# A change to a kernel

A Trainium2 kernel in raw Bass. Each change is traced through the code before it is run; then its result is given, and at the end why.

## The inputs

From the reference program:

~~~python
D_MODEL = 2048
BATCH = 1
SEQ = 256
DEPTH = 1
GRID_W = 64
N_MIXERS = 3
NORM_EPS = 1e-6
NEG_INF = -1e30
DA_HEADS = 8
DA_HEAD_DIM = 128
DA_WIDTH = DA_HEADS * 2 * DA_HEAD_DIM
DA_Q_BLOCK = 128
GLA_HEADS = 4
GLA_KEY_DIM = D_MODEL // 2
GLA_VAL_DIM = D_MODEL
GLA_DK = GLA_KEY_DIM // GLA_HEADS
GLA_DV = GLA_VAL_DIM // GLA_HEADS
GLA_GATE_RANK = 16
GLA_TAU = 16.0
GLA_CHUNK = 64
NA_HEADS = 64
NA_HEAD_DIM = 32
NA_WIDTH = NA_HEADS * NA_HEAD_DIM
NA_ROWS = 8
NA_COLS = 16
MOE_GROUPS = 4
MOE_EXPERTS_PER_GROUP = 8
MOE_EXPERTS = MOE_GROUPS * MOE_EXPERTS_PER_GROUP
MOE_TOP_K = 2
MOE_D_FF = 512
MOE_BLOCK = 128
kernel_name = "hybrid_diffattn_gla_natten_hmoe_encoder"
~~~

The reference program's inputs, by name, type and shape:

~~~text
x: float32 [1, 256, 2048]
c: float32 [1, 2048]
ada_w: float32 [1, 2048, 12288]
ada_b: float32 [1, 12288]
norm1_g: float32 [1, 2048]
norm2_g: float32 [1, 2048]
router_g_w: float32 [1, 2048, 4]
router_g_b: float32 [1, 4]
router_e_w: float32 [1, 2048, 32]
router_e_b: float32 [1, 32]
moe_w_gu: float32 [1, 32, 2048, 1024]
moe_w_d: float32 [1, 32, 512, 2048]
da_w_in: float32 [1, 2048, 6144]
da_w_out: float32 [1, 2048, 2048]
da_lam_q1: float32 [1, 128]
da_lam_k1: float32 [1, 128]
da_lam_q2: float32 [1, 128]
da_lam_k2: float32 [1, 128]
da_subln_g: float32 [1, 256]
gla_w_in: float32 [0, 2048, 6176]
gla_gate_w2_f: float32 [0, 16, 1024]
gla_gate_b_f: float32 [0, 1024]
gla_gate_w2_b: float32 [0, 16, 1024]
gla_gate_b_b: float32 [0, 1024]
gla_norm_g: float32 [0, 512]
gla_w_out: float32 [0, 2048, 2048]
na_w_in: float32 [0, 2048, 6144]
na_rpb: float32 [0, 64, 15, 31]
na_w_out: float32 [0, 2048, 2048]
final_g: float32 [2048]
~~~

## The kernel

This version passes the check below. Parts that the changes do not touch are left out, as marked.

~~~python
import math
from contextlib import ExitStack
import concourse.bass as bass
from concourse import mybir
P = 128
T = 256
TT = T // P
D = 2048
KT = D // P
HEADS, HD = 8, 128
VD = 2 * HD
EXPERTS, GROUPS, PER_GROUP = 32, 4, 8
FF = 512
FT = FF // P
SLOTS = 32
QUAD = 4
MAIN = EXPERTS // QUAD
EXTRA = 16
ITEMS = EXPERTS + EXTRA
# ... lines 20 to 30 left out
BIG = 1e30
class Chain:
    def __init__(self, engine, sem):
        self.engine, self.sem, self.base, self.n = engine, sem, 0, 0
    def link(self, ins):
        self.n += 1
        ins.then_inc(self.sem, 1)
        self.engine.wait_ge(self.sem, self.base + self.n)
    def start_loop(self, turn, per_turn):
        self.before, self.per_turn = self.base + self.n, per_turn
# ... lines 41 to 44 left out
def encoder_layer(nc, x, c, ada_w, ada_b, norm1_g, norm2_g, router_g_w, router_g_b, router_e_w, router_e_b,
# ... lines 46 to 48 left out
    ALU, ACT, AX = mybir.AluOpType, mybir.ActivationFunctionType, mybir.AxisListType
    X = AX.X
    ctx = ExitStack()
    with ctx:
# ... lines 53 to 64 left out
        before = sb("before", [P, P])
# ... lines 66 to 68 left out
        mod = sb("mod", [P, 96])
        a1 = sb("a1", [P, KT])
        a2 = sb("a2", [P, KT])
        silu_c = sb("silu_c", [P, KT])
        router_w = sb("router_w", [P, KT, GROUPS + EXPERTS])
        router_b = sb("router_b", [P, GROUPS + EXPERTS])
        slot_no = sb("slot_no", [P, SLOTS])
# ... lines 76 to 86 left out
        x_items = ada_ring[:, 2, :].rearrange("p (k s) -> p k s", k=KT)
        diag = ada_ring[:, 3, :].rearrange("p (k s) -> p k s", k=KT)
        gate1 = ada_ring[:, 2, :]
        def carve(start, *shape):
            n = math.prod(shape)
            v = arena[:, start:start + n]
            if len(shape) == 2:
                v = v.rearrange("p (a b) -> p a b", a=shape[0])
            if len(shape) == 3:
                v = v.rearrange("p (a b c) -> p a b c", a=shape[0], b=shape[1])
            return v
        q_t = carve(0, 2, 2, T)
        k_t = carve(1024, 2, 2, T)
        v_tok = carve(2048, 2, TT, VD)
        prob = carve(3072, TT, 2, T)
        prob_t = carve(4096, TT, TT, P)
        neg_dist = carve(4608, TT, T)
        o_norm = carve(5120, TT, VD)
        acc = carve(5632, 2, ADA_BLK)
        acc_more = carve(0, 2, ADA_BLK)
        acc_turn, acc_turn_last = region_a[:, 7 * ADA_BLK:], carve(4608, ADA_BLK)
        x_nat = held[:].rearrange("p (a d) -> p a d", a=TT)
        raw_vecs, raw_adab = o_norm[:, 0, 0:P], o_norm[:, 1, 0:P]
        raw_quads = carve(3072, RUN * P)
        o_items = carve(0, D)
        gate2 = carve(2048, D)
        sel = carve(4096, TT, QUAD, SLOTS)
        sel_w = carve(4352, TT, QUAD, SLOTS)
        sel_t = carve(4608, TT, P)
        hid_s = [carve(4864 + 128 * i, P) for i in range(4)]
        hid_t = carve(5376, FT, SLOTS)
        y_tmp = carve(5504, TT, T)
        rank1 = carve(6016, TT, ITEMS)
# ... lines 120 to 132 stand in the diff
        bias_part = arena[:, 6080:6116]
        extra_i = sb("extra_i", [P, EXTRA + 1], i32)
        psum = ctx.enter_context(nc.psum_tensor("psum", [P, 8, 512], f32))
        B_Q, B_K, B_V, B_S, B_AT, B_O, B_MOD = 0, 1, 2, 3, 5, 6, 7
        EARLY = ((0, 0), (0, 1), (1, 2), (0, 2), (1, 0), (1, 1))
        STEPS = ((0, 2), (2, 4), (4, 8), (8, 12), (12, 16))
        SHIFTED = (1, 2, 4, 6, 8)
# ... lines 140 to 146 stand in the diff
        PAIR_BANK = (B_AT, B_O, B_MOD, B_S)
        PAIR_AFTER = (3, 4, 4, 5)
        GATE1_BANK = (B_V, B_S, B_S + 1, B_MOD)
        B_G, B_GU, B_HT, B_D = 0, 4, 5, 6
        C_G, N1_G, F_G, SUB_G, LAM = 0, 16, 32, 48, 50
        QUAD_B, N2_QUAD = 2 * KT, 4 * KT
        SH1, SC1, G1, SH2, SC2, G2 = (KT * i for i in range(6))
        ssq, rstd = stat[:, 0:2], stat[:, 2:4]
        neg_max = stat[:, 4:8].rearrange("p (a b) -> p a b", a=2)
        den = stat[:, 8:12].rearrange("p (a b) -> p a b", a=2)
        rden = stat[:, 12:16].rearrange("p (a b) -> p a b", a=2)
        neg_lam = stat[:, 16:17]
        lam_tmp = stat[:, 17:21]
        osq, omid = stat[:, 21:23], stat[:, 23:25]
        ssq8 = stat[:, 26:42].rearrange("p (a b) -> p a b", a=2)
        w_loaded = [sem(f"w_loaded{i}") for i in range(RING)]
        spare_loaded = [sem(f"spare_loaded{i}") for i in range(len(SPARE))]
        half_loaded = sem("half_loaded")
        w_used = sem("w_used")
        early_loaded = [sem(f"early_loaded{i}") for i in range(6)]
        pair_loaded = [sem(f"pair_loaded{i}") for i in range(6)]
        early_done, part_done, part_kept, rest_done, rest_ready = map(
            sem, ("early_done", "part_done", "part_kept", "rest_done", "rest_ready"))
        ada_loaded = [sem(f"ada_loaded{i}") for i in range(ADA_CH)]
        ada_used = sem("ada_used")
        vecs_loaded, x_loaded, router_loaded, x_again = map(sem, ("vecs_loaded", "x_loaded", "router_loaded",
# ... lines 173 to 199 left out
        shifted, route_exp, assigned, ranked, tables_ready = map(
            sem, ("shifted", "route_exp", "assigned", "ranked", "tables_ready"))
        selw_ready, counted = sem("selw_ready"), sem("counted")
        sel_ready, selt_done, selt_copied, gathered, items_ready = map(
            sem, ("sel_ready", "selt_done", "selt_copied", "gathered", "items_ready"))
# ... lines 205 to 220 left out
        def early_cols(j):
            return slice(D * j, D * j + 2 * VD)
        def pair_cols(j):
            return slice(2 * VD + D * j, 4 * VD + D * j)
# ... lines 225 to 250 left out
        SECOND_GU, FIRST_DOWN, SECOND_DOWN = 4, 8, 10
        SCALED = 1024
        def last_block(q):
            s, at = moe_slot(None, SECOND_DOWN + q // 2), D * (q % 2)
            return ring[:, s, at:at + D].rearrange("p (k n) -> p k n", k=FT)
# ... lines 256 to 260 left out
        def load_spare(queue, i):
            m, j = SPARE[i]
            for half, dst in enumerate(spare_halves[i]):
                queue.dma_start(dst.rearrange("p (j x) -> p j x", j=1), w_gu(m)[:, j:j + 1, D * half:D * (half + 1)])\
# ... lines 265 to 280 left out
        def _(sp):
# ... lines 282 to 318 left out
            for kk in range(RUN):
                sp.dma_start(by_quad[:, kk, :, 0:GROUPS],
                             router_g_w[0].rearrange("(j p kk) n -> p kk j n", p=P, kk=RUN)[:, kk, :, :])\
                    .then_inc(router_loaded, 16)
                sp.dma_start(by_quad[:, kk, :, GROUPS:],
                             router_e_w[0].rearrange("(j p kk) n -> p kk j n", p=P, kk=RUN)[:, kk, :, :])\
                    .then_inc(router_loaded, 16)
            sp.dma_start(router_b[:, 0:GROUPS], router_g_b[0:1, :].to_broadcast([P, GROUPS])).then_inc(router_loaded, 16)
            sp.dma_start(router_b[:, GROUPS:],
                         router_e_b[0:1, :].to_broadcast([P, EXPERTS])).then_inc(router_loaded, 16)
# ... lines 329 to 340 left out
            def load_item(m, e, parts=range(RING), first=0):
                gu, dn = w_gu(e), w_d(e)
                for turn, j in enumerate(parts, first):
# ... lines 344 to 350 left out
                    elif j < 4:
# ... lines 352 to 367 left out
            with sp.If(extra_groups > 0):
                with sp.Fori(0, EXTRA // QUAD) as g:
                    with sp.If(g < extra_groups):
                        for j in range(QUAD):
                            e = sp.value_load(extra_i[0:1, bass.ds(g * QUAD + j, 1)], min_val=0, max_val=EXPERTS - 1)
# ... lines 373 to 375 left out
            with sp.Fori(QUAD, EXPERTS - 2) as e:
                load_item(extra_groups * QUAD + e, e)
            m = extra_groups * QUAD + (EXPERTS - 2)
            load_item(m, EXPERTS - 2, parts=range(4))
            load_item(m, EXPERTS - 1, parts=range(4), first=SECOND_GU)
            load_item(m, EXPERTS - 2, parts=(4, 5), first=FIRST_DOWN)
            dn = moe_w_d[0, EXPERTS - 1, :, :].rearrange("(j p kk) n -> p j kk n", p=P, kk=2)
            for q in range(4):
                sp.wait_ge(w_used, slot_free(m, SECOND_DOWN + q // 2))
                dst = last_block(q).rearrange("p (j kk) n -> p j kk n", kk=2)
                for j in range(2):
                    sp.dma_start(dst[:, j, :, :], dn[:, j, :, 512 * q:512 * (q + 1)]).then_inc(last_loaded[q], 16)
# ... lines 388 to 399 left out
        def _(gp):
# ... lines 401 to 408 left out
            nc.gpsimd.iota(slot_no[:], pattern=[[1, SLOTS]], base=1, channel_multiplier=0,
# ... lines 410 to 412 left out
            def load_ada(b, col, halves=False):
                for j in range(ADA_CH):
# ... lines 415 to 417 left out
                    dst = ada_ring[:, j, :].rearrange("p (k n) -> p k n", k=4)
                    for i in range(ADA_BLK // n):
                        gp.dma_start(dst[:, :, n * i:n * (i + 1)],
# ... lines 421 to 431 left out
            nc.gpsimd.tensor_tensor(diag, ident[:].unsqueeze(1).to_broadcast([P, KT, P]),
                                    mod[:, G1:G1 + KT].unsqueeze(2).to_broadcast([P, KT, P]), ALU.mult)\
# ... lines 434 to 436 left out
            nc.gpsimd.tensor_tensor(diag, ident[:].unsqueeze(1).to_broadcast([P, KT, P]),
                                    mod[:, G2:G2 + KT].unsqueeze(2).to_broadcast([P, KT, P]), ALU.mult)\
                .then_inc(diag_ready, 1)
            gp.wait_ge(gate_spread, 8)
            nc.gpsimd.tensor_tensor(diag, ident[:].unsqueeze(1).to_broadcast([P, KT, P]),
                                    vcols[:, F_G:F_G + KT].unsqueeze(2).to_broadcast([P, KT, P]), ALU.mult)\
# ... lines 443 to 445 left out
            for q in range(3):
                cols = slice(512 * q, 512 * (q + 1))
                gp.wait_ge(y_added, extra_groups * 8 + (8 * (MAIN - 1) + TT * q + TT))
                nc.gpsimd.tensor_tensor(x_res[:, :, cols], y_acc[:, :, cols],
                                        final_gain[:, cols].unsqueeze(1).to_broadcast([P, TT, 512]), ALU.mult)\
                    .then_inc(part_gained, 1)
        @block.tensor
        def _(pe):
# ... lines 454 to 486 left out
            for r in range(8):
# ... lines 488 to 491 left out
                for k in (2 * r, 2 * r + 1):
                    for a in range(TT):
                        at = (k % 2) * T + a * P
                        last = nc.tensor.transpose(psum[:, r % 4, at:at + P], x_tok[:, a, P * k:P * (k + 1)], ident[:])
                last.then_inc(x_transposed, 1)
            def scores(h, par):
                if h < 2:
                    pe.wait_ge(qkv_ready, 3 * h + 3)
                elif h < 4:
# ... lines 501 to 512 left out
            def transpose_probs(h):
# ... lines 514 to 517 left out
                for a in range(TT):
                    pe.wait_ge(a_ready, h * 2 + (a + 1))
                    for kk in range(TT):
                        at = (TT * a + kk) * P
                        last = nc.tensor.transpose(psum[:, B_AT, at:at + P], prob[:, a, 0, P * kk:P * (kk + 1)],
# ... lines 523 to 535 left out
            def transpose_out(h):
                for a in range(TT):
                    pe.wait_ge(o_normed, h * 2 + (a + 1))
                    for half in range(2):
                        at = half * T + a * P
                        last = nc.tensor.transpose(psum[:, B_AT, at:at + P], o_norm[:, a, P * half:P * (half + 1)],
# ... lines 542 to 712 left out
            def transpose_x1(ch):
# ... lines 714 to 716 left out
                for k in range(2):
                    for a in range(TT):
                        at = k * T + a * P
                        last = nc.tensor.transpose(psum[:, ch % 2, at:at + P], x_res[:, a, P * (2 * ch + k):P * (2 * ch + k + 1)],
                                                   ident[:])
                last.then_inc(x1_transposed, 1)
            def transpose_last(a):
                pe.wait_ge(x1_ready, PAIR + 2 * a + 2)
                pe.wait_ge(x1_copied, PAIR - 1 + a)
                for k in range(4):
                    cols = slice(P * (2 * PAIR + k), P * (2 * PAIR + k + 1))
# ... lines 728 to 789 left out
            for _ in range(KEEP_WARM):
                mm(psum[:, B_GU, 0:T], ident[:], x_res[:, 0, 0:T], start=True, stop=True)
            pe.wait_ge(assigned, 1)
            mm(psum[:, B_HT, 0:32], before[:], chosen[:, 0, :], start=True, stop=True)
            mm(psum[:, B_HT, 32:64], before[:], chosen[:, 1, :], start=True, stop=False)
            mm(psum[:, B_HT, 32:64], ones[:], chosen[:, 0, :], start=False, stop=True).then_inc(ranked, 1)
            mm(psum[:, B_D + 1, 0:32], ones[:], chosen[:, 0, :], start=True, stop=False)
            mm(psum[:, B_D + 1, 0:32], ones[:], chosen[:, 1, :], start=False, stop=True).then_inc(counted, 1)
            def moe_group(g, first=False, tail=False):
                pe.wait_ge(sel_ready, g + 1)
                if not first:
                    pe.wait_ge(y_added, g * 8)
                def gather(q):
                    for kk in range(4):
                        for a in range(TT):
                            k = 4 * q + kk
                            last = mm(psum[:, B_G + q, P * kk:P * (kk + 1)], x_res[:, a, P * k:P * (k + 1)],
                                      sel[:, a, :, :].rearrange("p a b -> p (a b)"), start=a == 0, stop=a == TT - 1)
                    last.then_inc(gathered, 1)
                def last_two():
                    m = g * QUAD + 2
                    for i, turn in ((2, 0), (3, SECOND_GU)):
                        for j in range(4):
# ... lines 813 to 816 left out
                            for kk in range(4):
                                k = 4 * j + kk
                                w = hidden_tiles(ring[:, s, 2 * FF * kk:2 * FF * (kk + 1)])
                                for n in range(4):
                                    last = mm(psum[32 * n:32 * n + 32, B_GU, 0:256].rearrange("p (a b) -> p a b", a=2),
                                              x_items[:, k, SLOTS * i:SLOTS * (i + 1)], w[:, :, n // 2, n % 2, :],
# ... lines 823 to 846 left out
                        pe.wait_ge(last_loaded[q], 32)
                        for k in range(FT):
                            for n in range(4):
                                last = mm(psum[32 * n:32 * n + 32, B_D + (q + 1) % 2, 0:P], hid_t2[:, k, :],
                                          last_block(q)[:, k, P * n:P * (n + 1)], start=k == 0, stop=k == FT - 1)
                        last.then_inc(last_d, 1)
                    def add(q):
                        pe.wait_ge(last_o, 4 * (q + 1))
                        for a in range(TT):
                            p = TT * q + a
                            if p >= 4:
                                pe.wait_ge(y_added, g * 8 + (p - 3))
                            mm(psum[:, B_G + p % 4, :], sel_t[:, a, :], o_items[:, 512 * q:512 * (q + 1)],
                               start=True, stop=True).then_inc(y_done, 1)
                    products(0)
                    products(1)
                    add(0)
                    products(2)
                    add(1)
                    products(3)
                    add(2)
                    add(3)
                gather(0)
                for i in range(2 if tail else QUAD):
                    m = g * QUAD + i
                    for j in range(4):
# ... lines 873 to 879 stand in the diff
                        else:
                            pe.wait_ge(w_loaded[s], moe_loads(m, j) * 16)
                        if halved:
                            pe.wait_ge(half_loaded, 16)
                        if i == 0:
                            pe.wait_ge(items_ready, g * 4 + (j + 1))
                        if j == 0 and not (first and i == 0):
                            pe.wait_ge(hid_ready, m)
                        for kk in range(4):
                            k = 4 * j + kk
                            row = half_home if halved and kk < 2 else ring[:, s, :]
                            w = hidden_tiles(row[:, 2 * FF * kk:2 * FF * (kk + 1)])
                            for n in range(4):
                                last = mm(psum[32 * n:32 * n + 32, B_GU, 0:256].rearrange("p (a b) -> p a b", a=2),
                                          x_items[:, k, SLOTS * i:SLOTS * (i + 1)],
                                          w[:, :, n // 2, n % 2, :] if spare is None else spare_gu(spare, kk, n),
# ... lines 896 to 901 stand in the diff
                        if not first:
                            pe.wait_ge(ht_copied, g * QUAD)
                        for a in range(TT):
                            last = nc.tensor.transpose(psum[:, B_HT, P * a:P * (a + 1)],
                                                       sel_w[:, a, :, :].rearrange("p a b -> p (a b)"), ident[:])
                        last.then_inc(selt_done, 1)
                    pe.wait_ge(hid_ready, m + 1)
                    if i == 0:
                        pe.wait_ge(selt_copied, g + 1)
                    nc.tensor.transpose(psum[:, B_HT, 0:P], hid_s[3], ident[:]).then_inc(ht_done, 1)
                    pe.wait_ge(ht_copied, m + 1)
                    if not (first and i < 2):
                        pe.wait_ge(o_ready, m * 4 - 4)
                    for j in (4, 5):
                        s = moe_slot(m, j)
                        w = ring[:, s, :].rearrange("p (k n f) -> p k n f", k=2, n=4)
                        pe.wait_ge(w_loaded[s], moe_loads(m, j) * 16)
                        for kk in range(2):
                            k = 2 * (j - 4) + kk
                            for n in range(4):
                                last = mm(psum[32 * n:32 * n + 32, B_D + i % 2, :], hid_t[:, k, :], w[:, kk, n, :],
                                          start=k == 0, stop=k == FT - 1)
                        last.then_inc(w_used, 1)
                    if first and i in (1, 2):
                        if i == 2:
                            pe.wait_ge(gate_ready, 8)
                        pe.wait_ge(diag_ready, i + 1)
                        for n in range(4):
                            spread_diag(n, B_G + n)
                if first:
# ... lines 932 to 935 left out
                for a in range(TT):
                    for n in range(4):
                        if first:
# ... lines 939 to 943 left out
                        mm(psum[:, B_G + n, :], sel_t[:, a, :], o_items[:, 512 * n:512 * (n + 1)],
                           start=True, stop=True).then_inc(y_done, 1)
            moe_group(0, first=True)
# ... lines 947 to 958 left out
        def _(act):
# ... lines 960 to 979 left out
            def copy_qkv(h, par, j):
                dst = (q_t, k_t, v_tok)[j][:, par, :, :].rearrange("p a b -> p (a b)")
# ... lines 982 to 984 left out
                elif n < 5:
# ... lines 986 to 988 left out
                A(dst, psum[:, B_Q + j if n is None else EARLY_BANK[n], :], ACT.Copy,
# ... lines 990 to 1023 left out
            def modulate(s):
                act.wait_ge(a1_ready, s + 1)
                act.wait_ge(mod_ready, SHIFTED[s])
                for k in range(*STEPS[s]):
                    A(h_t[:, k, :], h_t[:, k, :], ACT.Identity, scale=a1[:, k:k + 1],
                      bias=mod[:, SH1 + k:SH1 + k + 1]).then_inc(h_ready, 1)
# ... lines 1030 to 1082 left out
            for j in range(4):
                for a in range(TT):
                    cols = slice(512 * j, 512 * (j + 1))
# ... lines 1086 to 1117 left out
            def keep_spread(vec, first_spread, by_quads):
                for n in range(4):
                    act.wait_ge(gate_spread, first_spread + n)
                    dst, src = vec[:, 512 * n:512 * (n + 1)], psum[:, B_G + n, :]
                    if by_quads:
                        dst, src = by_feature(dst), by_tile(src)
                    A(dst, src, ACT.Copy).then_inc(gate_ready, 1)
            def moe_group(g, first=False, tail=False):
                for i in range(QUAD):
# ... lines 1127 to 1136 left out
                    dst = hid_t2 if tail and i == 3 else hid_t
                    A(dst.rearrange("p a b -> p (a b)"), psum[:, B_HT, 0:P], ACT.Copy).then_inc(ht_copied, 1)
                    if first and i == 1:
# ... lines 1140 to 1143 left out
                    if first and i == 2:
                        keep_spread(final_gain, 9, False)
            moe_group(0, first=True)
# ... lines 1147 to 1173 left out
        def _(dve):
# ... lines 1175 to 1197 left out
            def ada_chunk(b, par, j):
# ... lines 1199 to 1202 left out
                for kk in range(4):
                    k = 4 * j + kk
                    w = ada_ring[:, j, ADA_BLK * kk:ADA_BLK * (kk + 1)]
                    if k == 0:
                        ins = v.tensor_scalar(acc_b, w, silu_c[:, k:k + 1], None, ALU.mult)
                    else:
                        ins = v.scalar_tensor_tensor(out=acc_b, in0=w, scalar=silu_c[:, k:k + 1],
                                                     in1=acc_b, op0=ALU.mult, op1=ALU.add)
                    if kk < 3:
                        step.link(ins)
                ins.then_inc(ada_used, 1)
                dve.wait_ge(ada_used, b * ADA_CH + (j + 1))
            def keep_mod(b, par, col):
                dve.wait_ge(mod_summed, b + 1)
                v.tensor_tensor(mod[:, bass.ds(col, 4)], psum[:, B_MOD, 4 * par:4 * par + 4],
                                quads[:, bass.ds(col - QUAD_B, 4)], ALU.add).then_inc(mod_ready, 1)
            def keep_first(b):
                def by_vec(t, at):
                    return t[:, 0:2 * KT].rearrange("p (s k) -> p s k", s=2)[:, :, at]
                src = psum[:, B_MOD, 4 * (b % 2):4 * (b % 2) + 4]
                dve.wait_ge(mod_summed, b + 1)
                if b < 2:
                    at = slice(2 * b, 2 * b + 2)
                    v.tensor_tensor(by_vec(mod, at), src.rearrange("p (s k) -> p s k", s=2), by_vec(adab, at), ALU.add)\
                        .then_inc(mod_ready, 1)
                else:
                    at = slice(4 * (b // 2), 4 * (b // 2) + 4)
                    vec = SH1 if b % 2 else SC1
                    v.tensor_tensor(mod[:, vec + at.start:vec + at.stop], src, adab[:, vec + at.start:vec + at.stop],
                                    ALU.add).then_inc(mod_ready, 1)
# ... lines 1233 to 1235 left out
                v.scalar_tensor_tensor(out=a1[:, at], in0=mod[:, SC1 + at.start:SC1 + at.stop], scalar=1.0,
                                       in1=vcols[:, N1_G + at.start:N1_G + at.stop],
                                       op0=ALU.add, op1=ALU.mult).then_inc(a1_ready, 1)
# ... lines 1239 to 1241 left out
            v.tensor_scalar(rstd, ssq, 1.0 / D, EPS, ALU.mult, ALU.add).then_inc(x_mean, 1)
# ... lines 1243 to 1255 left out
            for n in range(3):
                at = slice(1024 * n, 1024 * (n + 1))
                step.link(v.tensor_tensor(region_a[:, 512:3584][:, at], region_a[:, 512:3584][:, at], held[:, at], ALU.add))
            def add_bias(h):
                step.link(v.tensor_scalar(neg_dist, neg_dist, 0.5, None, ALU.mult))
                for a in range(TT):
# ... lines 1262 to 1264 left out
                    v.tensor_tensor(prob[:, a, :, :], psum[:, B_S + a, :].rearrange("p (i k) -> p i k", i=2),
                                    neg_dist[:, a:a + 1, :].to_broadcast([P, 2, T]), ALU.add).then_inc(s_read, 1)
                    dve.wait_ge(s_read, h * 2 + (a + 1))
                    v.reduce_max(neg_max[:, a, :], prob[:, a, :, :], X, negate=True).then_inc(max_ready, 1)
            def combine(h):
                for a in range(TT):
# ... lines 1271 to 1274 left out
                    v.scalar_tensor_tensor(out=prob[:, a, 0, :], in0=prob[:, a, 1, :], scalar=rden[:, a, 1:2],
                                           in1=prob[:, a, 0, :], op0=ALU.mult, op1=ALU.add).then_inc(a_ready, 1)
            def out_rstd(h):
                dve.wait_ge(o_squared, h * 2 + 2)
                v.tensor_scalar(omid, osq, 1.0 / VD, EPS, ALU.mult, ALU.add).then_inc(o_mean, 1)
                dve.wait_ge(o_root, h + 1)
                v.reciprocal(omid, omid).then_inc(o_rstd, 1)
            def chunks(first, n):
                for at in range(first, first + n):
                    ada_chunk(at // ADA_CH, at // ADA_CH % 2, at % ADA_CH)
                    if at % ADA_CH == ADA_CH - 1 and at // ADA_CH > 8:
                        b = at // ADA_CH - 1
                        keep_mod(b, b % 2, 4 * b)
            def keep_rest(h, j):
# ... lines 1289 to 1292 left out
                dst = (q_t, k_t, v_tok)[j][:, h % 2, :, :].rearrange("p a b -> p (a b)")
                v.scalar_tensor_tensor(out=dst, in0=psum[:, B_Q + j, :], scalar=HD ** -0.5 if j == 0 else 1.0,
                                       in1=part0(h - 2, j), op0=ALU.mult, op1=ALU.add).then_inc(rest_ready, 1)
            def head(h, first, ahead=4):
                add_bias(h - 1)
                combine(h - 1)
                chunks(first, 8)
                out_rstd(h - 1)
                chunks(first + 8, ahead)
# ... lines 1302 to 1332 left out
            out_rstd(HEADS - 1)
            ada_chunk(23, 1, 3)
            dve.wait_ge(mod_ready, 23)
            step.link(v.scalar_tensor_tensor(out=a2[:], in0=mod[:, SC2:SC2 + KT], scalar=1.0,
                                             in1=quads[:, N2_QUAD:N2_QUAD + KT], op0=ALU.add, op1=ALU.mult))
            dve.wait_ge(router_loaded, 160)
            v.tensor_tensor(router_wa, router_w[:], a2[:].unsqueeze(2).to_broadcast([P, KT, 36]), ALU.mult)\
                .then_inc(router_scaled, 1)
            keep_mod(23, 1, 92)
            step.link(v.tensor_tensor(bias_parts, router_w[:], mod[:, SH2:SH2 + KT].unsqueeze(2).to_broadcast([P, KT, 36]),
                                      ALU.mult))
            v.reduce_sum(bias_part, bias_parts.rearrange("p k n -> p n k"), X).then_inc(bias_parted, 1)
            dve.wait_ge(bias_parted, 1)
            dve.wait_ge(gate_ready, 4)
            dve.wait_ge(x_turned, 4 * TT)
            for ch in range(PAIR):
                cols = slice(VD * ch, VD * (ch + 1))
                dve.wait_ge(w_used, QKV_CH + ch + 1)
                if ch:
                    dve.wait_ge(x1_ready, ch)
                v.tensor_tensor(y_tmp, psum[:, OUT_BANK[ch], :].rearrange("p (a n) -> p a n", a=TT),
                                gate1[:, cols].unsqueeze(1).to_broadcast([P, TT, VD]), ALU.mult).then_inc(y_read, 1)
                dve.wait_ge(y_read, ch + 1)
                for a in range(TT):
                    x1 = out_chunk(x_res[:, a, :], ch)
                    ins = v.tensor_tensor(x1, x1, by_feature(y_tmp[:, a, :]), ALU.add)
                ins.then_inc(x1_ready, 1)
# ... lines 1360 to 1366 stand in the diff
                    dve.wait_ge(pair_done, i + 1)
                else:
                    dve.wait_ge(w_used, QKV_CH + ch + 1)
                dve.wait_ge(x1_ready, PAIR + i)
                v.tensor_tensor(y_tmp[:, a, :], psum[:, PAIR_BANK[i], 0:VD], gate1[:, cols], ALU.mult).then_inc(y_read, 1)
                dve.wait_ge(y_read, PAIR + i + 1)
                x1 = out_chunk(x_res[:, a, :], ch)
                v.tensor_tensor(x1, x1, by_feature(y_tmp[:, a, :]), ALU.add).then_inc(x1_ready, 1)
            dve.wait_ge(x1_squared, OUT_CH * TT)
            step.link(v.reduce_sum(ssq, ssq8, X))
            v.tensor_scalar(rstd, ssq, 1.0 / D, EPS, ALU.mult, ALU.add).then_inc(x1_mean, 1)
            dve.wait_ge(x1_root, 1)
            step.link(v.reciprocal(rstd, rstd))
            dve.wait_ge(logits_added, OUT_CH)
            for a in range(TT):
                step.link(v.scalar_tensor_tensor(out=logits[:, a, :], in0=psum[:, B_LOGIT, 36 * a:36 * (a + 1)],
                                                 scalar=rstd[:, a:a + 1], in1=router_b[:], op0=ALU.mult,
                                                 op1=ALU.add))
            lg = logits[:, :, 0:GROUPS]
            def first_max(hot, src, n, top, back, got):
                shape = [P, TT, n]
                step.link(v.reduce_max(top, src, X))
                step.link(v.tensor_tensor(hot, src, top.unsqueeze(2).to_broadcast(shape), ALU.is_equal))
# ... lines 1390 to 1419 stand in the diff
                                             in1=chosen, op0=ALU.add, op1=ALU.mult))
            n_over, counts, first, upto = rt_n
            def weigh():
                dve.wait_ge(counted, 1)
                step.link(v.tensor_copy(counts, psum[:, B_D + 1, 0:32]))
                dve.wait_ge(route_exp, 2)
                step.link(v.reduce_sum(r_top, rt_exp_in, X))
                step.link(v.reciprocal(r_top, r_top))
                step.link(v.tensor_scalar_add(r_got, rt_gap, 1.0))
# ... lines 1429 to 1438 stand in the diff
                    step.link(v.scalar_tensor_tensor(out=n_over, in0=counts, scalar=float(SLOTS * k), in1=n_over,
                                                     op0=ALU.is_gt, op1=ALU.add))
                src, dst = n_over, upto
                for sh in (1, 2, 4, 8, 16):
                    step.link(v.tensor_copy(dst[:, 0:sh], src[:, 0:sh]))
                    step.link(v.tensor_tensor(dst[:, sh:], src[:, sh:], src[:, 0:EXPERTS - sh], ALU.add))
                    src, dst = dst, (first if dst is upto else upto)
                assert src is upto
                step.link(v.tensor_tensor(first, upto, n_over, ALU.subtract))
                own, tmp = over
                wide = [P, EXTRA, EXPERTS]
                step.link(v.tensor_scalar_add(item_no, slot_no[:, 0:EXTRA], -1.0))
                step.link(v.tensor_tensor(own, item_no.unsqueeze(2).to_broadcast(wide),
                                          first.unsqueeze(1).to_broadcast(wide), ALU.is_ge))
                step.link(v.tensor_tensor(tmp, item_no.unsqueeze(2).to_broadcast(wide),
                                          upto.unsqueeze(1).to_broadcast(wide), ALU.is_lt))
                step.link(v.tensor_tensor(own, own, tmp, ALU.mult))
                def pick(dst, table):
                    step.link(v.tensor_tensor(tmp, own, table.unsqueeze(1).to_broadcast(wide), ALU.mult))
                    step.link(v.reduce_sum(dst, tmp, X))
                pick(item_a, first)
                step.link(v.tensor_tensor(item_a, slot_no[:, 0:EXTRA], item_a, ALU.subtract))
                for a in range(TT):
                    pick(item_b, rank1[:, a, 0:EXPERTS])
                    step.link(v.scalar_tensor_tensor(out=rank1[:, a, EXPERTS:], in0=item_a, scalar=-float(SLOTS),
                                                     in1=item_b, op0=ALU.mult, op1=ALU.add))
                    pick(weight[:, a, EXPERTS:], weight[:, a, 0:EXPERTS])
                step.link(v.tensor_scalar_add(first, slot_no[:], -1.0))
                pick(item_b, first)
                step.link(v.tensor_copy(extra_i[:, 0:EXTRA], item_b))
                step.link(v.tensor_scalar(item_a[:, 0:4], item_no[:, 0:4], float(QUAD), upto[:, EXPERTS - 1:EXPERTS],
                                          ALU.mult, ALU.is_lt))
                step.link(v.reduce_sum(item_b[:, 0:1], item_a[:, 0:4], X))
                v.tensor_copy(extra_i[:, EXTRA:EXTRA + 1], item_b[:, 0:1]).then_inc(tables_ready, 1)
                dve.wait_ge(tables_ready, 1)
            def moe_group(g, tab, first_group=False, tail=False):
                wide4 = [P, QUAD, SLOTS]
                for a in range(TT):
                    r = rank1[:, a, bass.ds(tab * QUAD, QUAD)]
                    step.link(v.tensor_tensor(sel_w[:, a, :, :], slot_no[:].unsqueeze(1).to_broadcast(wide4),
                                              r.unsqueeze(2).to_broadcast(wide4), ALU.is_equal))
                for a in range(TT):
                    ins = v.tensor_scalar(sel[:, a, :, :], sel_w[:, a, :, :], rstd[:, a:a + 1], None, ALU.mult)
                    if a < TT - 1:
                        step.link(ins)
# ... lines 1484 to 1497 stand in the diff
                    w = weight[:, a, bass.ds(tab * QUAD, QUAD)]
                    ins = v.tensor_tensor(sel_w[:, a, :, :], sel_w[:, a, :, :], w.unsqueeze(2).to_broadcast(wide4),
                                          ALU.mult)
                    if a < TT - 1:
                        step.link(ins)
                ins.then_inc(selw_ready, 1)
                def keep_last(q):
                    dve.wait_ge(last_d, q + 1)
                    for n in range(4):
                        rows, cols = slice(32 * n, 32 * n + 32), slice(512 * q + P * n, 512 * q + P * (n + 1))
                        v.tensor_tensor(o_items[96:P, cols], psum[rows, B_D + (q + 1) % 2, 0:P], gate2[rows, cols],
                                        ALU.mult).then_inc(last_o, 1)
                def add_last(q):
                    for a in range(TT):
                        p = TT * q + a
                        cols = slice(512 * q, 512 * (q + 1))
                        dve.wait_ge(y_done, g * 8 + (p + 1))
                        v.tensor_tensor(y_acc[:, a, cols], y_acc[:, a, cols], psum[:, B_G + p % 4, :], ALU.add)\
                            .then_inc(y_added, 1)
                for i in range(QUAD):
                    m = g * QUAD + i
                    dve.wait_ge(gate_exp, m + 1)
                    step.link(v.tensor_scalar_add(hid_s[1], hid_s[0], 1.0))
                    step.link(v.reciprocal(hid_s[2], hid_s[1]))
                    step.link(v.tensor_tensor(hid_s[1], hid_s[2], psum[:, B_GU, 0:P], ALU.mult))
                    v.tensor_tensor(hid_s[3], hid_s[1], psum[:, B_GU, P:2 * P], ALU.mult).then_inc(hid_ready, 1)
# ... lines 1524 to 1530 left out
                    for n in range(4):
                        cols = slice(512 * n, 512 * (n + 1))
# ... lines 1533 to 1537 left out
                    if first_group and i == 2:
                        plan_further_items()
                if tail:
                    keep_last(0)
                    keep_last(1)
                    add_last(0)
                    keep_last(2)
                    add_last(1)
                    keep_last(3)
                    add_last(2)
                    add_last(3)
                    return
                if first_group:
                    dve.wait_ge(gate_ready, 12)
                    dve.wait_ge(o_ready, 4 * QUAD)
                    for n in range(4):
                        cols = slice(512 * n, 512 * (n + 1))
                        v.tensor_tensor(o_items[:, cols], o_items[:, cols], gate2[:, cols], ALU.mult)\
                            .then_inc(o_gated, 1)
                    dve.wait_ge(y_started, 1)
                for a in range(TT):
                    for n in range(4):
                        at = 4 * a + n
                        cols = slice(512 * n, 512 * (n + 1))
                        dve.wait_ge(y_done, g * 8 + (at + 1))
                        v.tensor_tensor(y_acc[:, a, cols], y_acc[:, a, cols], psum[:, B_G + n, :], ALU.add)\
                            .then_inc(y_added, 1)
# ... lines 1565 to 1571 stand in the diff
                    with dve.If(g < extra_groups):
                        step.start_loop(g, per_group)
                        moe_group(g + 1, g + MAIN)
                    dve.end_ifs()
            dve.end_ifs()
            step.end_loop(0)
            with dve.Fori(1, MAIN - 1) as g:
                step.start_loop(extra_groups + (g - 1), per_group)
                moe_group(extra_groups + g, g)
            step.end_loop(0)
            step.start_loop(extra_groups + (MAIN - 2), per_group)
            moe_group(extra_groups + (MAIN - 1), MAIN - 1, tail=True)
            dve.wait_ge(part_squared, 4 * TT)
            v.reduce_sum(ssq, ssq8[:, :, 0:4], X).then_inc(x2_ready, 1)
            dve.wait_ge(x2_ready, 1)
            v.tensor_scalar(rstd, ssq, 1.0 / D, EPS, ALU.mult, ALU.add).then_inc(x2_mean, 1)
            dve.wait_ge(x2_root, 1)
            v.reciprocal(rstd, rstd).then_inc(fin_step, 1)
            dve.wait_ge(fin_step, 1)
            dve.wait_ge(part_gained, 3)
            v.tensor_scalar(x_res[:, 0, 0:SCALED], x_res[:, 0, 0:SCALED], rstd[:, 0:1], None, ALU.mult).then_inc(out_ready, 1)
            for a in range(TT):
                v.scalar_tensor_tensor(out=x_res[:, a, 1536:], in0=y_acc[:, a, 1536:], scalar=rstd[:, a:a + 1],
                                       in1=final_gain[:, 1536:], op0=ALU.mult, op1=ALU.mult).then_inc(out_ready, 1)
_INS = ['x', 'c', 'ada_w', 'ada_b', 'norm1_g', 'norm2_g', 'router_g_w', 'router_g_b', 'router_e_w', 'router_e_b',
        'moe_w_gu', 'moe_w_d', 'da_w_in', 'da_w_out', 'da_lam_q1', 'da_lam_k1', 'da_lam_q2', 'da_lam_k2',
        'da_subln_g', 'final_g']
# ... lines 1599 to 1613 left out
~~~

## The check

Each version is built for the chip and then run in the instruction-level simulator with its race detector on. The run must end, and the outputs must be finite and agree with the reference within bounds. A version can fail by a data race, a semaphore race, a deadlock, NaN or inf, wrong values, a read of memory that it has not written, or a refusal by the build. The simulator fills memory that was never written with NaN and refuses most reads of bytes that still belong to an earlier tile.

## Change 1, to the kernel above

~~~diff
--- before.py
+++ after.py
@@ -120,13 +120,12 @@
         weight = carve(6112, TT, ITEMS)
         rt = carve(6208, 448)
         logits = rt[:, 0:72].rearrange("p (a n) -> p a n", a=TT)
-        by_group = rt[:, 72:136].rearrange("p (a n) -> p a n", a=TT * GROUPS)
+        e_log = rt[:, 72:136].rearrange("p (a n) -> p a n", a=TT)
         chosen = rt[:, 136:200].rearrange("p (a n) -> p a n", a=TT)
-        e_log, e_log2, e_hot1, e_hot2 = (rt[:, 200 + 16 * i:216 + 16 * i].rearrange("p (a n) -> p a n", a=TT)
-                                         for i in range(4))
+        e_hot1, e_hot2 = (rt[:, at:at + 64].rearrange("p (a n) -> p a n", a=TT) for at in (200, 362))
         g_hot, rt_exp_in = (rt[:, 264 + 8 * i:272 + 8 * i].rearrange("p (a n) -> p a n", a=TT) for i in range(2))
         r_top, r_got, r_e1, r_e2, rt_gap = (rt[:, 280 + 2 * i:282 + 2 * i] for i in range(5))
-        back8 = rt[:, 290:298]
+        back = carve(4608, EXPERTS)
         rt_n = [rt[:, 298 + 32 * i:330 + 32 * i] for i in range(4)]
         item_no, item_a, item_b = rt[:, 0:16], rt[:, 16:32], rt[:, 32:48]
         bias_parts = arena[:, 5504:6080].rearrange("p (k n) -> p k n", k=KT)
@@ -140,7 +139,7 @@
         HALF_CH = CH // 2
         EARLY_BANK = (B_Q, B_K, B_S + 1, B_V, B_AT, B_O)
         B_LOGIT = 2
-        KEEP_WARM = 14
+        KEEP_WARM = 8
         OUT_BANK = (B_Q, B_K, B_AT, B_O, B_S, B_S + 1, B_AT, B_O)
         PAIR = OUT_CH - 2
         PAIR_ORDER = ((0, PAIR), (0, PAIR + 1), (1, PAIR), (1, PAIR + 1))
@@ -873,7 +872,9 @@
                         s = moe_slot(m, j)
                         spare = SPARE.index((i, j)) if first and (i, j) in SPARE else None
                         halved = first and (i, j) == HALF_SPARE
-                        if i == 0 and j < 3:
+                        if i == 0 and first and j:
+                            gather(j + 1) if j < 3 else None
+                        elif i == 0 and j < 3:
                             gather(j + 1)
                         if spare is not None:
                             pe.wait_ge(spare_loaded[spare], 32)
@@ -896,6 +897,8 @@
                                           start=k == 0, stop=k == KT - 1)
                         if j < 3:
                             last.then_inc(w_used, 1)
+                        if first and i == 0 and j == 0:
+                            gather(1)
                     last.then_inc(w_used, 1)
                     if i == 0:
                         pe.wait_ge(selw_ready, g + 1)
@@ -1360,7 +1363,7 @@
                 if ch == 2:
                     dve.wait_ge(bias_spread, 1)
                     step.link(v.tensor_tensor(router_b[:], router_b[:], psum[:, B_MOD, 0:36], ALU.add))
-            step.link(v.tensor_scalar(back8, slot_no[:, 0:8], -1.0, 9.0, ALU.mult, ALU.add))
+            step.link(v.tensor_scalar(back, slot_no[:, 0:EXPERTS], -1.0, EXPERTS + 1.0, ALU.mult, ALU.add))
             for i, (a, ch) in enumerate(PAIR_ORDER):
                 cols = slice(VD * ch, VD * (ch + 1))
                 if a == 0:
@@ -1390,30 +1393,19 @@
                 step.link(v.tensor_tensor(hot, hot, back.unsqueeze(1).to_broadcast(shape), ALU.mult))
                 step.link(v.reduce_max(got, hot, X))
                 step.link(v.tensor_tensor(hot, hot, got.unsqueeze(2).to_broadcast(shape), ALU.is_equal))
-            first_max(g_hot, lg, GROUPS, r_top, back8[:, 4:8], r_got)
+            first_max(g_hot, lg, GROUPS, r_top, back[:, EXPERTS - GROUPS:], r_got)
+            step.link(v.tensor_scalar(g_hot, g_hot, BIG, -BIG, ALU.mult, ALU.add))
+            step.link(v.tensor_tensor(e_log.rearrange("p a (g e) -> p a g e", g=GROUPS),
+                                      logits[:, :, GROUPS:].rearrange("p a (g e) -> p a g e", g=GROUPS),
+                                      g_hot.unsqueeze(3).to_broadcast([P, TT, GROUPS, PER_GROUP]), ALU.add))
+            first_max(e_hot1, e_log, EXPERTS, r_e1, back, r_got)
+            step.link(v.scalar_tensor_tensor(out=e_log, in0=e_hot1, scalar=-BIG, in1=e_log, op0=ALU.mult, op1=ALU.add))
+            first_max(e_hot2, e_log, EXPERTS, r_e2, back, r_got)
+            v.tensor_tensor(chosen, e_hot1, e_hot2, ALU.add).then_inc(assigned, 1)
+            dve.wait_ge(assigned, 1)
             v.tensor_tensor(rt_exp_in, lg, r_top.unsqueeze(2).to_broadcast([P, TT, GROUPS]), ALU.subtract)\
                 .then_inc(shifted, 1)
-            for a in range(TT):
-                part = by_group[:, GROUPS * a:GROUPS * (a + 1), :]
-                step.link(v.tensor_tensor(part, logits[:, a, GROUPS:].rearrange("p (g e) -> p g e", g=GROUPS),
-                                          g_hot[:, a, :].unsqueeze(2).to_broadcast([P, GROUPS, PER_GROUP]),
-                                          ALU.mult))
-                step.link(v.reduce_sum(e_log[:, a, :], part.rearrange("p g e -> p e g"), X))
-            first_max(e_hot1, e_log, PER_GROUP, r_e1, back8, r_got)
-            step.link(v.scalar_tensor_tensor(out=e_log2, in0=e_hot1, scalar=-BIG, in1=e_log, op0=ALU.mult,
-                                             op1=ALU.add))
-            first_max(e_hot2, e_log2, PER_GROUP, r_e2, back8, r_got)
             v.tensor_tensor(rt_gap, r_e2, r_e1, ALU.subtract).then_inc(shifted, 1)
-            step.link(v.tensor_tensor(e_log, e_hot1, e_hot2, ALU.add))
-            def outer(dst, per_expert):
-                for a in range(TT):
-                    ins = v.tensor_tensor(dst[:, a, :].rearrange("p (g e) -> p g e", g=GROUPS),
-                                          g_hot[:, a, :].unsqueeze(2).to_broadcast([P, GROUPS, PER_GROUP]),
-                                          per_expert[:, a:a + 1, :].to_broadcast([P, GROUPS, PER_GROUP]), ALU.mult)
-                    if a < TT - 1:
-                        step.link(ins)
-                return ins
-            outer(chosen, e_log).then_inc(assigned, 1)
             dve.wait_ge(ranked, 1)
             step.link(v.scalar_tensor_tensor(out=rank1[:, :, 0:EXPERTS],
                                              in0=psum[:, B_HT, 0:64].rearrange("p (a n) -> p a n", a=TT), scalar=1.0,
@@ -1429,10 +1421,9 @@
                 step.link(v.reciprocal(r_got, r_got))
                 step.link(v.tensor_tensor(r_e1, r_top, r_got, ALU.mult))
                 step.link(v.tensor_tensor(r_e2, r_e1, rt_gap, ALU.mult))
-                step.link(v.tensor_tensor(e_hot1, e_hot1, r_e1.unsqueeze(2).to_broadcast([P, TT, PER_GROUP]), ALU.mult))
-                step.link(v.tensor_tensor(e_hot2, e_hot2, r_e2.unsqueeze(2).to_broadcast([P, TT, PER_GROUP]), ALU.mult))
-                step.link(v.tensor_tensor(e_hot1, e_hot1, e_hot2, ALU.add))
-                step.link(outer(weight[:, :, 0:EXPERTS], e_hot1))
+                step.link(v.tensor_tensor(e_hot1, e_hot1, r_e1.unsqueeze(2).to_broadcast([P, TT, EXPERTS]), ALU.mult))
+                step.link(v.tensor_tensor(e_hot2, e_hot2, r_e2.unsqueeze(2).to_broadcast([P, TT, EXPERTS]), ALU.mult))
+                step.link(v.tensor_tensor(weight[:, :, 0:EXPERTS], e_hot1, e_hot2, ALU.add))
             def plan_further_items():
                 step.link(v.tensor_scalar(n_over, counts, float(SLOTS), None, ALU.is_gt))
                 for k in range(2, T // SLOTS):
@@ -1484,14 +1475,12 @@
                 ins.then_inc(sel_ready, 1)
                 dve.wait_ge(sel_ready, g + 1)
                 for q in range(4):
-                    ks = slice(4 * q, 4 * q + 4)
                     dve.wait_ge(gathered, g * 4 + (q + 1))
-                    step.link(v.tensor_tensor(x_items[:, ks, :],
-                                              psum[:, B_G + q, :].rearrange("p (k s) -> p k s", k=4),
-                                              a2[:, ks].unsqueeze(2).to_broadcast([P, 4, P]), ALU.mult))
-                    v.tensor_tensor(x_items[:, ks, :], x_items[:, ks, :],
-                                    mod[:, SH2 + 4 * q:SH2 + 4 * q + 4].unsqueeze(2).to_broadcast([P, 4, P]), ALU.add)\
-                        .then_inc(items_ready, 1)
+                    for kk in range(4):
+                        k = 4 * q + kk
+                        ins = v.tensor_scalar(x_items[:, k, :], psum[:, B_G + q, P * kk:P * (kk + 1)], a2[:, k:k + 1],
+                                              mod[:, SH2 + k:SH2 + k + 1], ALU.mult, ALU.add)
+                    ins.then_inc(items_ready, 1)
                 if first_group:
                     weigh()
                 for a in range(TT):
@@ -1565,7 +1554,7 @@
                 dve.wait_ge(y_added, g * 8 + 8)
                 v.memset(stat[:, 42:43], 0.0)
             moe_group(0, 0, first_group=True)
-            per_group = TT + (TT - 1) + 4 + (TT - 1) + 3 * QUAD
+            per_group = TT + (TT - 1) + (TT - 1) + 3 * QUAD
             extra_groups = dve.value_load(extra_i[0:1, EXTRA:EXTRA + 1], min_val=0, max_val=EXTRA // QUAD)
             with dve.If(extra_groups > 0):
                 with dve.Fori(0, EXTRA // QUAD) as g:
~~~

### Trace

1. The hunks in order.
 - Tables: `by_group`, `e_log2` and `back8` go. `e_log` becomes `rt[:, 72:136]`, `e_hot1` 200:264, `e_hot2` 362:426, and `back = carve(4608, EXPERTS)`.
 - `KEEP_WARM` goes from 14 to 8.
 - The tensor engine's `moe_group`, before chunk j: a new branch `if i == 0 and first and j`, then `elif i == 0 and j < 3`. It touches banks `B_G + q` and semaphore `gathered`.
 - The same loop, after chunk j: `if first and i == 0 and j == 0: gather(1)`.
 - `back` is filled from `slot_no`, 32 wide.
 - Routing: 32-wide masked maxima, `assigned` earlier, `shifted` later.
 - `weigh`: 32-wide products written into `weight`.
 - `x_items`: four `tensor_scalar` instructions per quarter, no link, one `items_ready`.
 - `per_group` loses 4.

2. Tables: do the new ranges clash? `rt_n[i]` is `298 + 32 * i`, so `first` is 362:394 and `upto` is 394:426, and `e_hot2` covers both. `weigh()` last reads `e_hot2`. `first` and `upto` are first written in `plan_further_items`, called at `i == 2` of the first group, later on the same queue and behind links. `counts` at 330:362 is clear of it. 200:264 ends where `g_hot` begins. No clash here.

3. `back` at 4608:4640 lies under `neg_dist`, `acc_turn_last` and `sel_t`. It is written after `keep_mod(23, 1, 92)`, which waits for `mod_summed` 24, and after the last `add_bias`. `sel_t` is filled after `selt_done`, which follows `selw_ready`, which the vector engine raises after all its routing. The readers of `acc_turn_last` are in left-out lines. As far as the printed lines go, `back` is written by a linked `tensor_scalar` and read before `assigned`.

4. Values of the routing. `slot_no` is 1..32, so `back` is 32..1, and `back[:, EXPERTS - GROUPS:]` is 4..1, first index highest. `g_hot` 1 becomes 0, and 0 becomes -1e30. Adding a logit to -1e30 stays -1e30 in fp32, so `first_max` over 32 finds the best of the chosen group. That entry then drops to about -1e30, and the second maximum comes from the seven others of the group. Finite and right.

5. Operand shapes there: `e_log` as p a g e, logits with steps 36, 8, 1, and `g_hot.unsqueeze(3)` with steps 4, 1, 0. Each has three free dimensions. The Trainium skill, in its page on vector scalar operands, gives `tensor_tensor` three 3-D patterns, and its SBUF page carries partitions in a separate channel count. Three free dimensions fit that reading.

6. `chosen` increments `assigned` once, and the vector engine waits for it before going on. `shifted` is still raised twice, `rt_exp_in` first and `rt_gap` second. `r_top` is not overwritten until `weigh`, behind `dve.wait_ge(route_exp, 2)`. `KEEP_WARM` only changes how many filler products go into bank 4. Both close.

7. Now the gather order, run by hand with `first=True`, i = 0. `gather(0)` stands before the loop: `gathered` = 1.
 - j = 0: `if i == 0 and first and j` has j equal to 0, so it is false. Control goes to `elif i == 0 and j < 3`, which does not test `first`. It is true, so `gather(1)` is issued: `gathered` = 2. Chunk 0 waits `items_ready` 1 and runs. Then `if first and i == 0 and j == 0: gather(1)` issues it again: `gathered` = 3.
 - j = 1: the first branch is true, `gather(2)`: `gathered` = 4.
 - j = 2: `gather(3)`: `gathered` = 5.
 - j = 3: None.
 So the first group raises `gathered` five times, where four quarters exist.

8. Does anything keep the second `gather(1)` off its reader? `gather` contains no wait. The last wait on the tensor queue before it that concerns the vector engine is `pe.wait_ge(items_ready, g * 4 + (j + 1))` with j = 0, value 1, raised after quarter 0 is read from bank 0. The vector engine, on `dve.wait_ge(gathered, g * 4 + (q + 1))` with q = 1, value 2, is released by the first `gather(1)` and reads `psum[:, B_G + 1, ...]` in four `tensor_scalar` instructions. The second `gather(1)` writes that same bank, and nothing makes it wait for `items_ready` 2. The read and the write are unordered. The bytes would be equal, yet the PSUM page says a tensor-engine write and a vector read in one bank and quadrant at once is a collision that raises an error and returns wrong data.

9. The next quarter: q = 2 waits for 3, which the second `gather(1)` provides. `gather(2)` is issued after that increment, so the vector engine can read bank `B_G + 2` before or while `gather(2)` writes it. Bank 2 then holds the logits or another leftover. The tensor queue's wait for `items_ready` 2 stands in chunk 1, after `gather(2)` is issued, and orders nothing the other way. Likewise q = 3 waits for 4, raised by `gather(2)`, ahead of `gather(3)`.

10. Could the count stall anything? No wait is met late, and from q = 2 of group 0 on each is met early: in group 1 the value 5 is already there at q = 0, so its read of bank 0 is loose too. No hang follows. All increments come from one queue in program order, so it is the data that is unordered.

11. The remaining places. `x_items`: input in PSUM, two fp32 [P, 1] scalars, output in SBUF, and one increment on the last of four instructions of a strict FIFO engine. Legal. Removing `step.link` there takes four links per group, and `per_group` drops by 4: TT, TT-1, TT-1 and 3 per item remain. `weigh`'s links sit before the loops, outside that constant. All agree.

12. Weighing: routing, tables and link counts stand. The fault met first is the repeated `gather(1)` in group 0. Its rewrite of bank 1 against the vector read is unordered on every schedule, and it also shifts `gathered` by one, so that bank 2 is read ahead of its write. The `elif` lacks a test that would keep j = 0 of the first group out. Wrong items and outputs would follow later, but the race detector should report the PSUM conflict first. The forecast is a data race.

Verdict before the run: it fails with a data race (chance of passing: 3 in 100).

### Result

The version failed with a data race.

~~~text
PsumBankConflict: PSUM bank conflict (core 0): PE WRITE(psum) and the earlier DVE READ(psum) both use PSUM bank 1, partitions 0-31, and nothing orders them: the earlier instruction is DVE instruction #629 and engine PE is only synchronized with DVE instructions through #625.
Prior Instruction I-6474 : DVE TensorScalarPtr out=[dt.float32@ada_ring_set+4992:[[8192, 128], [1, 128]]] in=[dt.float32@psum_set+896:[[4096, 128], [1, 128]], dt.float32@a2_set+7:[[16, 128], [1, 1]], dt.float32@mod_set+55:[[96, 128], [1, 1]]] op0=AluOpType.mult reverse0=False op1=AluOpType.add reverse1=False apply_transpose=False is_tensor_scalar_addr=False is_scalar_tensor_tensor=False is_tensor_tensor_scan=False negate_second_output=False  update:S[items_ready]++1
Current Instruction I-2474 :  PE Matmult out=[dt.float32@psum_set+512:[[4096, 128], [1, 128]]] in=[dt.float32@arena_set+4096:[[6656, 128], [1, 128]], dt.float32@region_b_set+512:[[4096, 128], [1, 128]]] start_tensor_calc=True stop_tensor_calc=False tile_size=(128, 128) tile_position=(0, 0) 
~~~

## Trying a fix

Steps 7 and 8 found it: the PE write at psum+512 is the second `gather(1)`; the DVE read at psum+896 is quarter 1's fourth `tensor_scalar`, instruction #629, while PE knows only #625, the end of quarter 0. The `elif` must exclude `first`, leaving one late `gather(1)`.

~~~diff
--- before.py
+++ after.py
@@ -875,5 +875,5 @@
                         if i == 0 and first and j:
                             gather(j + 1) if j < 3 else None
-                        elif i == 0 and j < 3:
+                        elif i == 0 and not first and j < 3:
                             gather(j + 1)
                         if spare is not None:
~~~

Group 0 now issues gathers 0, 1, 2, 3 once each, so `gathered` reaches 4 and each quarter's read follows its own write; later groups keep the old order. Quarter 1 is issued after chunk 0 and before the wait for `items_ready` 2, so nothing waits on itself. What remains is a fault the first one hid, such as an overlap of `back` with a buffer in left-out lines. The printed ranges and link counts agree, so that risk is small. Chance of passing: 90 in 100.

The patched version passed the check.

The run confirms that a single `gather(1)` in the first group, issued after chunk 0, removes the reported conflict, and that no fault the check can see stood behind it; the patched version was not run on a chip. The patch cures the fault: it takes away the duplicate write and adds no wait. It gives up no part of the change, and later groups keep their order. The shorter `KEEP_WARM` and the placing of `back` passed only together with the rest.

## Why change 1 failed

The deciding rule is the one on the Trainium skill's PSUM page: accesses by two engines to one bank and quadrant must be ordered, whatever values they carry. Before the change one `gather(j + 1)` stood before each of chunks 0 to 2, so the gathers filled each bank once in the group, and each count of `gathered` stood for one filled bank.

A run on a chip can go wrong too: the same page says overlapping accesses raise `PSUM_COLLISION` and corrupt the read. The surplus increment also lets bank 2 be read before `gather(2)` has filled it. Neither was run on a chip.

The trace in hindsight. Step 7 decided it by running j = 0 to 3 by hand and counting five increments; step 8 then named the pair of accesses, the engines and the bank reported. Its remark that the bytes would be equal holds only once the second `gather(1)` is complete: after the product with `a == 0`, which has `start` set, the columns hold a partial sum until the product with `a == 1` is added, so a read in between could take wrong values even without a collision. Step 9's shifted count is a second effect of the same duplicate: the patched version raises `gathered` four times and does not have it. Its early reads of banks 2 and 3 are not in the message, which names only the conflict on bank 1. The patched version passes with what steps 2 to 6 and 11 accepted, as far as the simulator checks it: the overlaid tables, the 32-wide routing, the three-dimensional operands and `per_group`. Step 3 rested partly on left-out lines for the readers of `acc_turn_last`, and said so.

To carry over. When a special first trip moves a call elsewhere and an `elif` follows, run the excluded index through the `elif` and count the semaphore increments against the waits. A repeated PSUM write and another engine's read of the same bank and quadrant must be ordered, by a wait of the later one's own or by one that already stands before it.
